# A change to a kernel

A Trainium2 kernel in Tile. Each change is traced through the code before it is run; then its result is given, and at the end why.

## The inputs

From the reference program:

~~~python
D_MODEL = 1024
BATCH = 1
SEQ = 256
DEPTH = 2
MIX_WIDTH = D_MODEL
GDN_HEADS = 4
GDN_HEAD_DIM = 128
GDN_WIDTH = GDN_HEADS * GDN_HEAD_DIM
GDN_CONV = 4
GDN_CHUNK = 64
NSA_HEADS = 8
NSA_KV_HEADS = 2
NSA_HEAD_DIM = 64
NSA_WIDTH = NSA_HEADS * NSA_HEAD_DIM
NSA_KV_WIDTH = NSA_KV_HEADS * NSA_HEAD_DIM
CMP_LEN = 32
CMP_STRIDE = 16
CMP_HIDDEN = 2 * NSA_HEAD_DIM
SEL_BLOCK = 64
N_SELECT = 16
WINDOW = 512
Q_BLOCK = 128
ROPE_THETA = 500000.0
ROT_DIM = NSA_HEAD_DIM // 4
D_FF = 2816
N_ADA = 9
NORM_EPS = 1e-6
IN_SIZES = (3 * GDN_WIDTH, GDN_WIDTH, GDN_HEADS, GDN_HEADS,
            NSA_WIDTH, NSA_KV_WIDTH, NSA_KV_WIDTH, NSA_KV_WIDTH,
            NSA_KV_WIDTH, NSA_KV_WIDTH, NSA_KV_WIDTH, 3 * NSA_HEADS)
IN_WIDTH = sum(IN_SIZES)
N_MIXERS = 2
N_META = 16
BLOCK = 128
EPS = 1e-6
NEG_INF = -1e30
FOX_HEADS = 16
FOX_HEAD_DIM = D_MODEL // FOX_HEADS
FOX_IN = 3 * D_MODEL + FOX_HEADS
FOX_FORGET_BIAS = 2.0
HG_HEADS = 8
HG_KEY_DIM = 128
N_GROUPS = 4
TOP_K = 2
def setup_inputs(seed=0):
    out = dict(first_inputs(seed))
    for name, value in second_inputs(seed + 1).items():
        if name != "x":
            out[name + "_2"] = value
    return out
def setup_inputs(seed=0):
    import zlib
    import numpy as np
    out = dict(_drawn_inputs(seed))
    spreads = {}
    factors = {'norm_g': 2.789,
     'gdn_norm_g': 5.031,
     'cmp_pe_k': 4.696,
     'nsa_norm_g': 4.081,
     'fox_norm_2': 3.613,
     'fox_b_f_2': 2.75,
     'fox_q_norm_2': 4.021,
     'fox_k_norm_2': 7.068,
     'hg_norm_2': 3.996,
     'hg_b_f_2': 64.0,
     'hg_lb_logits_2': 2.976,
     'hg_o_norm_2': 14.468,
     'moe_b_grp_2': 23.765,
     'moe_b_rt_2': 16.221,
     'moe_norm_2': 6.003}
    for name, (base, spread) in spreads.items():
        noise = np.random.default_rng([zlib.crc32(name.encode()), seed]).standard_normal(out[name].shape)
        drawn = base * np.exp(spread * noise) if base else spread * noise
        out[name] = jnp.asarray(drawn.astype(out[name].dtype))
    for name, factor in factors.items():
        out[name] = (out[name] * factor).astype(out[name].dtype)
    return out
~~~

## The kernel

This version passes the check below. Parts that the changes do not touch are left out, as marked.

~~~python
import math
from contextlib import ExitStack
import numpy as np
import concourse.bass as bass
from concourse import mybir
F32 = mybir.dt.float32
F32R = mybir.dt.float32r
BF16 = mybir.dt.bfloat16
I32 = mybir.dt.int32
AF = mybir.ActivationFunctionType
OP = mybir.AluOpType
AX = mybir.AxisListType
PSUM = bass.MemoryType.PSUM
P = 128
T1 = 256
T2 = 272
D = 1024
KD = 8
EPS = 1e-6
LN_EXP = "natural_log_exp_and_others"
class Ring:
    def __init__(self, *pools):
        self.slots, self.at = [p for p, n in pools for _ in range(n)], 0
    def next(self):
        p = self.slots[self.at]
        self.at = (self.at + 1) % len(self.slots)
        return p
class Kernel:
    def __init__(self, tc, I, ctx):
        self.tc, self.nc, self.I, self.ctx = tc, tc.nc, I, ctx
        ep = ctx.enter_context
        self.cp = ep(tc.tile_pool(name="const", bufs=1))
        self.hp = ep(tc.tile_pool(name="h", bufs=1))
        self.tp = ep(tc.tile_pool(name="t", bufs=2))
        self.pp = ep(tc.tile_pool(name="ps", bufs=2, space=PSUM))
        self.ahead, self.parts, self.soon, self.sums = [], [], None, {}
        self.uid = 0
    def name(self, s):
        self.uid += 1
        return f"{s}_{self.uid}"
    def tile(self, pool, shape, dt=F32, tag=None, bufs=None):
        kw = {} if bufs is None else {"bufs": bufs}
        return pool.tile(list(shape), dt, name=self.name(tag), tag=tag, **kw)
    def bank(self, tag, bufs=2):
        return self.tile(self.pp, [P, 512], F32, tag=tag, bufs=bufs)
    def pool(self, st, name, n, **kw):
        return st.enter_context(self.tc.tile_pool(name=self.name(name), bufs=n, reuse_waits="tile", **kw))
    def buffers(self, st, raws, ws=0):
        self.raw1 = self.pool(st, "raw", raws), raws
        self.raws = Ring(self.raw1)
        if ws:
            self.split_buffers(st, ws)
    def split_buffers(self, st, ws):
        self.w1 = (self.pool(st, "wh", ws), self.pool(st, "wl", ws)), ws
        self.ws = Ring(self.w1)
    def more(self, st, raws, ws=0):
        new = lambda n, b: self.pool(st, n, b, side="right")
        if raws:
            self.raws = Ring((new("rawx", raws), raws), self.raw1)
        if ws:
            self.ws = Ring(((new("whx", ws), new("wlx", ws)), ws), self.w1)
        st.callback(self.less)
    def less(self):
        self.raws, self.ws = Ring(self.raw1), Ring(self.w1)
    def tables(self, s):
        return self.tc.keep_in_program_order(self.nc.scalar.preload_act_table_set(s)).ins
    def load(self, src, cols):
        return self.ahead.pop(0) if self.ahead else self.fetch(src, cols)
    def fetch(self, src, cols):
        t = self.tile(self.raws.next(), [P, 2048], tag="raw")
        self.fetched = self.nc.sync.dma_start(t[:, :cols], src).ins
        return t[:, :cols]
    def load_ahead(self, srcs):
        self.ahead = [self.load(s, c) for s, c in srcs]
    def consts(self, pool):
        nc, I = self.nc, self.I
        self.cols = [self.tile(p, I[f"cols{b}"].shape, tag="cols") for b, p in enumerate((pool, self.cp))]
        self.cstt = {b: self.tile(p, I[f"cst{b}"].shape, tag=f"cst{b}") for b, p in ((0, pool), (4, self.cp), (1, pool))}
        nc.scalar.dma_start(self.cols[0], I["cols0"])
        self.ones = self.tile(self.cp, [P, P], tag="ones")
        nc.vector.memset(self.ones, 1.0)
        self.eps = self.tile(self.cp, [P, 1], tag="eps")
        nc.vector.memset(self.eps, EPS)
        self.onec = self.ones[:, 0:1]
        self.eps2 = self.tile(self.cp, [P, 1], tag="eps2")
        nc.vector.memset(self.eps2, EPS * EPS)
        self.qsc = self.tile(self.cp, [P, 1], tag="qsc")
        nc.vector.memset(self.qsc, -0.5 * math.log(P))
    def more_consts(self, pool):
        nc, I = self.nc, self.I
        nc.sync.dma_start(self.cols[1], I["cols1"])
        for b in self.cstt:
            nc.sync.dma_start(self.cstt[b], I[f"cst{b}"])
        self.masks(pool, "caus")
        self.sutri = self.tile(self.cp, [P, P], BF16, tag="sutrib")
        self.onesb = self.tile(self.cp, [P, P], BF16, tag="onesb")
        nc.vector.tensor_copy(self.sutri, self.cst("sutri"))
        nc.vector.memset(self.onesb, 1.0)
    def masks(self, pool, key):
        nc = self.nc
        self.identb = self.tile(pool, [P, P], BF16, tag="identb")
        self.caus = self.tile(pool, [P, P], BF16, tag="causb")
        nc.vector.tensor_copy(self.identb, self.cst("ident"))
        nc.vector.tensor_copy(self.caus, self.cst(key))
    def col(self, key, n=1):
        return self.lcol(key, 0, n)
    def split_w(self, raw, n, engine=None):
        nc = self.nc
        if self.parts:
            return self.parts.pop(0)
        return self.new_parts(raw, n, engine)
    def new_parts(self, raw, n, engine=None):
        nc = self.nc
        wh, wl = (self.tile(p, [P, 1024], F32R, tag="w") for p in self.ws.next())
        nc.scalar.activation(wh[:, :n], raw, AF.Copy)
        (engine or nc.vector).tensor_sub(wl[:, :n], raw, wh[:, :n])
        return wh, wl
    def split_ahead(self, srcs, n=None):
        ws = [self.load(s, c) for s, c in srcs]
        todo = [w[:, a:a + 1024] for w in ws for a in range(0, w.shape[1], 1024)]
        self.ahead, self.parts = ws + self.ahead, [self.split_w(w, 1024) for w in todo[:n]]
    def mm3(self, ps, raw, nk, h, T, k0=0, first=True, last=True, engine=None):
        self.products(ps, self.split_w(raw, nk * P, engine), 0, nk, h, T, k0, first, last)
    def products(self, ps, w, w0, nk, h, T, k0=0, first=True, last=True):
        nc = self.nc
        (wh, wl), (hh, hl) = w, h
        for k in range(nk):
            a, b = (t[:, (w0 + k) * P:(w0 + k + 1) * P] for t in (wh, wl))
            nc.tensor.matmul(ps[:, :T], a, hh[:, k0 + k, :T], start=first and k == 0, stop=False)
            nc.tensor.matmul(ps[:, :T], a, hl[:, k0 + k, :T], start=False, stop=False)
            nc.tensor.matmul(ps[:, :T], b, hh[:, k0 + k, :T], start=False, stop=last and k == nk - 1)
    def ss_begin(self):
        self.ss = self.bank("e", 1)
    def ss_add(self, xk, k, T):
        nc = self.nc
        sq = self.tile(self.tp, [P, T2], tag="sq")
        nc.scalar.activation(sq[:, :T], xk, AF.Square)
        nc.tensor.matmul(self.ss[:, :T], self.ones, sq[:, :T], start=k == 0, stop=k == KD - 1)
    def ss_slow(self, xk, k, T, scale=1.0, key="ss"):
        nc, sums = self.nc, self.sums
        if k == 0:
            sums[key] = self.tile(self.tp, [P, T2], tag="rstd")[:, :T]
        sq = self.tile(self.tp, [P, T2], tag="sq")[:, :T] if k else sums[key]
        nc.scalar.activation(sq, xk, AF.Square, scale=scale)
        if 0 < k < KD - 1:
            nc.gpsimd.tensor_add(sums[key], sums[key], sq)
        if k >= KD - 2:
            nc.tensor.matmul(getattr(self, key)[:, :T], self.ones, sums[key] if k < KD - 1 else sq,
                             start=k < KD - 1, stop=k == KD - 1)
    def rstd(self, T, n=D):
        nc = self.nc
        r = self.tile(self.tp, [P, T2], tag="rstd")
        nc.scalar.activation(r[:, :T], self.ss[:, :T], AF.Ln, bias=self.eps, scale=1.0 / n)
        self.scaled = nc.scalar.activation(r[:, :T], r[:, :T], AF.Exp, scale=-0.5).ins
        return r
    def norm_split(self, x, r, gs, shift, T):
        nc = self.nc
        hh = self.tile(self.hp, [P, KD, T2], F32R, tag="hh")
        hl = self.tile(self.hp, [P, KD, T2], F32R, tag="hl")
        for k in range(KD):
            t = self.tile(self.tp, [P, T2 + 16], tag="nrm")
            nc.vector.scalar_tensor_tensor(t[:, :T], x[:, k, :T], gs[:, k:k + 1], r[:, :T], op0=OP.mult, op1=OP.mult)
            if shift is None:
                nc.scalar.activation(hh[:, k, :T], t[:, :T], AF.Copy)
                last = nc.vector.tensor_sub(hl[:, k, :T], t[:, :T], hh[:, k, :T])
            else:
                self.shifted = nc.scalar.activation(hh[:, k, :T], t[:, :T], AF.Identity, bias=shift[:, k:k + 1]).ins
                last = nc.vector.scalar_tensor_tensor(hl[:, k, :T], t[:, :T], shift[:, k:k + 1], hh[:, k, :T],
                                                      op0=OP.add, op1=OP.subtract)
        self.normed = last.ins
        return hh, hl
    def ada_begin(self, pool):
        nc = self.nc
        self.cs = self.tile(pool, [P, D], tag="cs")
        nc.sync.dma_start(self.cs, self.I["c"].partition_broadcast(P))
        nc.scalar.activation(self.cs, self.cs, AF.Silu)
        self.mod = [self.tile(pool, [P, 72], tag=f"mod{l}") for l in range(2)]
    def ada(self, l, t):
        nc = self.nc
        w = self.fetch(self.I["ada_w"][l, t], 2048)
        m = self.mod[l][:, 2 * t:2 * t + 2]
        for i in range(2):
            wi = w[:, i * D:(i + 1) * D]
            nc.vector.tensor_tensor_reduce(wi, wi, self.cs, scale=1.0, scalar=0.0, op0=OP.mult, op1=OP.add,
                                           accum_out=m[:, i:i + 1])
        nc.vector.tensor_add(m, m, self.lcol("ada_b", l, 72)[:, 2 * t:2 * t + 2])
    def fill_plan(self, items, steps):
        self.fill_items, self.fill_n, self.fill_steps, self.fill_at = list(items), len(items), steps, 0
    def fill(self):
        self.fill_at += 1
        while self.fill_items and (self.fill_n - len(self.fill_items)) * self.fill_steps < self.fill_at * self.fill_n:
            with self.tc.issue_after(self.normed):
                self.ada(*self.fill_items.pop(0))
    def fill_rest(self):
        while self.fill_items:
            self.ada(*self.fill_items.pop(0))
    def mod_vec(self, l, i):
        nc = self.nc
        m = self.mod[l]
        gs = self.tile(self.tp1, [P, KD], tag="gs")
        o, g = (3 * i + 1) * 8, self.lcol("norm_g", 3 * l + i, 8)
        for a in range(0, KD, 2):
            nc.vector.scalar_tensor_tensor(gs[:, a:a + 2], m[:, o + a:o + a + 2], 1.0, g[:, a:a + 2],
                                           op0=OP.add, op1=OP.mult)
        return gs, m[:, 3 * i * 8:(3 * i + 1) * 8], m[:, (3 * i + 2) * 8:(3 * i + 3) * 8]
    def ffn(self, l, i, h, x, gate, final=None):
        nc, I = self.nc, self.I
        T = T1
        with ExitStack() as st:
            fp = st.enter_context(self.tc.tile_pool(name=self.name("ffn"), bufs=1, reuse_waits="tile"))
            ah = self.tile(fp, [P, 22, T], F32R, tag="ah")
            al = self.tile(fp, [P, 22, T], F32R, tag="al")
            lead = []
            for f in range(22):
                if (l, i, f) == (0, 0, 0):
                    lead = [(self.bank("ab"[a % 2]), w) for a, w in enumerate(self.lead)]
                    for k in range(KD):
                        for ps, w in lead:
                            self.products(ps, w, k, 1, h, T, k, k == 0, k == KD - 1)
                if lead:
                    g, u = (lead.pop(0)[0] for _ in range(2))
                else:
                    w = self.load(I["ffn_w_in"][l, i, f], 2048)
                    if self.soon and f == 4:
                        with self.tc.issue_after(self.fetched):
                            self.soon()
                        self.soon = None
                    g, u = self.bank("a"), self.bank("b")
                    with ExitStack() as sw:
                        if (l, i) == (0, 0):
                            sw.enter_context(self.tc.issue_after(self.normed))
                            sw.enter_context(self.tc.issue_after(self.shifted))
                        self.mm3(g, w[:, 0:1024], KD, h, T)
                        self.mm3(u, w[:, 1024:2048], KD, h, T)
                s = self.tile(self.tp1, [P, T], tag="silu")
                nc.scalar.activation(s, g[:, :T], AF.Silu)
                nc.vector.tensor_mul(s, s, u[:, :T])
                nc.scalar.activation(ah[:, f, :], s, AF.Copy)
                nc.vector.tensor_sub(al[:, f, :], s, ah[:, f, :])
                self.fill()
            self.tables(LN_EXP)
            hg = self.tile(self.tp1, [P, KD], tag="hg")
            nc.vector.tensor_scalar_mul(hg, gate, 0.5)
            self.ss_begin()
            if final is not None:
                self.ss2 = self.bank("c")
            for m in range(KD):
                ps = self.bank("a")
                for hf in range(2):
                    w = self.load(I["ffn_w_out"][l, i, m, hf], 1408)
                    for k0, nk in ((0, 6), (6, 5)):
                        self.mm3(ps, w[:, k0 * P:(k0 + nk) * P], nk, (ah, al), T, hf * 11 + k0,
                                 hf + k0 == 0, hf == 1 and k0 == 6)
                nc.vector.scalar_tensor_tensor(x[:, m, :T], ps[:, :T], hg[:, m:m + 1], x[:, m, :T], op0=OP.mult, op1=OP.add)
                self.ss_slow(x[:, m, :T], m, T)
                if final is not None:
                    g = final[:, m:m + 1]
                    self.ss_slow(x[:, m, :T], m, T, g, "ss2")
                    nc.vector.tensor_scalar_mul(x[:, m, :T], x[:, m, :T], g)
                self.fill()
    def rope_tables(self, pool):
        nc = self.nc
        cosF = self.tile(pool, [P, T1], tag="cosF")
        sinF = self.tile(pool, [P, T1], tag="sinF")
        with self.tc.tile_pool(name="rope", bufs=1) as rp:
            pi = self.tile(rp, [P, T1], I32, tag="pi")
            nc.sync.dma_start(pi, self.I["pos"].partition_broadcast(P))
            ang = self.tile(rp, [P, T1], tag="ang")
            nc.vector.tensor_copy(ang, pi)
            nc.vector.tensor_scalar_mul(ang, ang, self.col("invf"))
            for dst, turn in ((sinF, 0.0), (cosF, 0.25)):
                n = self.tile(rp, [P, T1], tag="turns")
                r = self.tile(rp, [P, T1], tag="angr")
# ... lines 274 to 284 left out
    def cst(self, key, n=P):
        b, o = CST[key]
        return self.cstt[b][:, o:o + n]
    def block_consts(self, b, pool):
        t = self.tile(pool, self.I[f"cst{b}"].shape, tag=f"cst{b}")
        self.tc.keep_in_program_order(self.nc.scalar.dma_start(t, self.I[f"cst{b}"]))
        self.cstt[b] = t
    def mm(self, out, lhsT, rhs, start=True, stop=True):
        return self.nc.tensor.matmul(out, lhsT, rhs, start=start, stop=stop)
    def lcol(self, key, l, n):
        b, o = COLS[key]
        return self.cols[b][:, o + l * n:o + (l + 1) * n]
    def mix(self, l, h, x, gate, cosF, sinF):
        nc, I, mm, tile, bank = self.nc, self.I, self.mm, self.tile, self.bank
        T = T1
        TT, STT, TS, ACT = (nc.vector.tensor_tensor, nc.vector.scalar_tensor_tensor,
                            nc.vector.tensor_scalar, nc.scalar.activation)
        ident, ones = self.cst("ident"), self.ones
        with ExitStack() as st:
# ... lines 304 to 314 left out
            def project(i):
                key = order[i]
                if i % 2 == 0:
                    n = min(2, len(order) - i) * 1024
                    proj["w"] = self.load(I["mix_w_in"][l, i // 2][:, :n], n)
                w = proj["w"][:, (i % 2) * 1024:(i % 2) * 1024 + 1024]
                ps = bank("a")
                self.mm3(ps, w, KD, h, T)
                return ps
# ... lines 324 to 349 left out
            def late(*a, **kw):
                with self.tc.issue_after(pin):
                    ACT(*a, **kw)
            sg = tile(mp, [P, 2, 32], tag="sg")
# ... lines 354 to 357 left out
            def gdn():
# ... lines 359 to 383 left out
                for a in range(4):
# ... lines 385 to 390 left out
                    late(r, ss, AF.Ln, bias=self.eps)
                    ACT(r, r, AF.Exp, scale=-0.5, bias=self.qsc if a < 2 else 0.0)
                    v = qkv[:, 2 * a:2 * a + 2, :].rearrange("p a b -> p (a b)")
                    nc.vector.tensor_mul(v, v, r)
# ... lines 395 to 399 left out
                for p in range(2):
# ... lines 401 to 403 left out
                    R = bank("b")
# ... lines 405 to 414 left out
                for p in range(2):
# ... lines 416 to 419 left out
                    R = bank("b")
# ... lines 421 to 423 left out
                    L = bank("c")
                    for hd in range(4):
                        mm(L[:, hd * P:(hd + 1) * P], qkv[:, 4 + hd, cs], kb[:, hd, :])
                    LT = tile(gp, [P, 4, P], tag="LT", bufs=2)
# ... lines 428 to 439 left out
                def scores(p):
                    cs = slice(p * P, (p + 1) * P)
                    at = bank("b")
                    for hd in range(4):
                        mm(at[:, hd * P:(hd + 1) * P], qkv[:, 4 + hd, cs], qkv[:, hd, cs])
                    attn[p] = decT[:, 4 * p:4 * p + 4, :]
                    TT(attn[p], v4(at), attn[p], op=OP.mult)
                    TT(qkv[:, 0:4, cs], qkv[:, 0:4, cs], eg[:, 4 * p:4 * p + 4, :], op=OP.mult)
                def by_token(p):
                    cs = slice(p * P, (p + 1) * P)
                    kps, vps = bank("b"), bank("c")
                    for hd in range(4):
                        nc.tensor.transpose(kps[:, hd * P:(hd + 1) * P], qkv[:, 4 + hd, cs], ident)
                        nc.tensor.transpose(vps[:, hd * P:(hd + 1) * P], qkv[:, 8 + hd, cs], ident)
                    kbg, kg, vb = (tile(self.lp, [P, 4, P], tag=s, bufs=2) for s in ("kbg", "kg", "vb"))
                    bc = lambda c: c.unsqueeze(2).to_broadcast([P, 4, P])
                    TT(kbg, v4(kps), bc(kbs[:, 4 * p:4 * p + 4]), op=OP.mult)
                    TT(kg, v4(kps), bc(kgs[:, 4 * p:4 * p + 4]), op=OP.mult)
                    TT(vb, v4(vps), bc(sg[:, p, 0:4]), op=OP.mult)
                    tok[p] = (kbg, kg, vb)
                along = {1: lambda: scores(0), 2: lambda: scores(1), 3: lambda: by_token(0), 4: lambda: by_token(1)}
                for lv in range(1, 6):
                    for p in range(2):
                        CT = tile(gp, [P, 4, P], tag="CT", bufs=2)
# ... lines 464 to 467 left out
                        X = tile(gp, [P, 4, P], tag="X", bufs=2)
# ... lines 469 to 482 left out
                S = tile(self.lp, [P, 4, P], tag="S")
# ... lines 484 to 493 left out
                for ch in range(4):
# ... lines 495 to 509 left out
                    if ch < 3:
# ... lines 511 to 513 left out
                        if ch == 0:
                            nc.vector.tensor_copy(f4(S), sp)
                        else:
                            for hd in range(4):
                                e = eg[:, 4 * p + hd, o + 63:o + 64]
                                STT(S[:, hd, :], S[:, hd, :], e, sp[:, hd * P:(hd + 1) * P], op0=OP.mult, op1=OP.add)
            steps, left = gdn(), [GDN_MAX]
            def beside(n):
                for _ in range(n):
                    if left[0]:
                        left[0] -= 1
                        next(steps)
            attention = self.nsa(l, nm, jp, project, nsa, sg, cosF, sinF, beside)
            js.close()
# ... lines 528 to 543 left out
            done = 0
            for n, _ in enumerate(steps):
                if n in ATT:
                    attend(done)
# ... lines 548 to 564 left out
            def out(c, hf):
                w = self.load(I["mix_w_out"][l, c, hf], 2048)
                for a in range(2):
                    parts = self.split_w(w[:, a * 1024:(a + 1) * 1024], 1024)
                    for b in range(2):
                        self.products(acc[2 * a + b], parts, 4 * b, 4, (yh, yl), T, 4 * hf, hf == 0, hf == 1)
                        if hf:
                            m = 4 * c + 2 * a + b
                            STT(x[:, m, :T], acc[2 * a + b][:, :T], gate[:, m:m + 1], x[:, m, :T], op0=OP.mult, op1=OP.add)
                            self.ss_slow(x[:, m, :T], m, T)
# ... lines 575 to 583 left out
    def nsa(self, l, mp, jp, project, nsa, sg, cosF, sinF, beside):
        nc, I, mm, tile, bank = self.nc, self.I, self.mm, self.tile, self.bank
        T = T1
        TT, STT, ACT = nc.vector.tensor_tensor, nc.vector.scalar_tensor_tensor, nc.scalar.activation
        ident = self.cst("ident")
        KC, VC, KS, VS, KW, VW = range(6)
        def rope(c):
            ps = bank("d", 1)
            mm(ps[:, :T], self.cst("rot"), nsa[:, c, :])
            t = tile(jp, [P, T], tag="rt", bufs=2)
            TT(t, ps[:, :T], sinF, op=OP.mult)
            TT(nsa[:, c, :], nsa[:, c, :], cosF, op=OP.mult)
            TT(nsa[:, c, :], nsa[:, c, :], t, op=OP.add)
        def inputs(c):
            ps = project(17 + c)
            ACT(nsa[:, c, :], ps[:, :T], AF.Copy, scale=0.125 if c >= 6 else 1.0)
            if c not in (VC, VS, VW):
                rope(c)
            beside(STEPS[0])
# ... lines 603 to 605 left out
        for s, c in enumerate((KC, VC)):
# ... lines 607 to 611 left out
            A = tile(jp, [P, 16, 30], tag="cmpA")
# ... lines 613 to 631 left out
        KB = tile(jp, [P, 30], tag="KB")
# ... lines 633 to 637 left out
        E = tile(jp, [P, 4, 32], tag="cmpE")
# ... lines 639 to 644 left out
        VB = tile(mp, [P, 8, 64], tag="VB")
# ... lines 646 to 656 left out
        PC = tile(jp, [P, 2, 4, 32], tag="PC")
# ... lines 658 to 685 left out
        PT = tile(mp, [P, T], tag="PTc")
# ... lines 687 to 730 left out
    def fox(self, norm, x, xs):
        nc, I, mm, tile, bank = self.nc, self.I, self.mm, self.tile, self.bank
        T = T2
        TT, STT, ACT = nc.vector.tensor_tensor, nc.vector.scalar_tensor_tensor, nc.scalar.activation
        ident, ones = self.cst("ident"), self.ones
        BL = [(0, 16), (16, P), (16 + P, P)]
        with ExitStack() as st:
            self.split_buffers(st, 4)
            op = self.pool(st, "foxo", 1)
# ... lines 740 to 772 left out
            def project(j):
                qk = []
                for i, nm in enumerate("qkv"):
# ... lines 776 to 781 left out
                    if i < 2:
# ... lines 783 to 788 left out
                        ACT(r[:, :T], r[:, :T], AF.Exp, scale=-0.5)
                        STT(t, ps[:, :T], gq if i == 0 else self.col("fox_k"), r[:, :T], op0=OP.mult, op1=OP.mult)
                        qk.append(t)
                    else:
                        ACT(t, ps[:, :T], AF.Copy)
                        vp = bank("e", 1)
# ... lines 795 to 844 left out
    def out_proj(self, l, w_dram, h, x):
        nc, T = self.nc, T2
        self.ss_begin()
        self.lgp = self.bank("d", 1)
        for m in range(KD):
            if m % 2 == 0:
                w = self.load(w_dram[m // 2], 2048)
            ps = self.bank("a")
            self.mm3(ps, w[:, (m % 2) * 1024:(m % 2) * 1024 + 1024], KD, h, T)
            nc.vector.tensor_add(x[:, m, :], ps[:, :T], x[:, m, :])
            self.route_add(l, m, x)
    def decay_bounds(self, pool):
        nc, ACT, TT = self.nc, self.nc.scalar.activation, self.nc.vector.tensor_tensor
        lb, l1, nbf = (self.tile(self.rp, [P, 8], tag=t) for t in ("lb", "l1", "nbf"))
        e0, e1, s = (self.tile(pool, [P, 8], tag=t) for t in ("lbe0", "lbe1", "lbs"))
# ... lines 860 to 874 left out
    def before_experts(self, xs):
        self.rawx = self.pool(xs, "rawx", RAWX, side="right"), RAWX
    def hgrn(self, x, xs):
        nc, I, mm, tile, bank = self.nc, self.I, self.mm, self.tile, self.bank
        T = T2
        TT, STT, TS, ACT = (nc.vector.tensor_tensor, nc.vector.scalar_tensor_tensor,
# ... lines 881 to 883 left out
        with ExitStack() as st:
# ... lines 885 to 892 left out
            r = self.rstd(T)
            with self.tc.issue_after(self.scaled):
                self.split_ahead([(I["hg_w_in"][0], 2048)], 1)
            h = self.norm_split(x, r, self.col("hg_n", KD), None, T)
            def project(u):
                if u % 2 == 0:
                    cur["w"] = self.load(I["hg_w_in"][u // 2], 2048)
                ps = bank("a")
                self.mm3(ps, cur["w"][:, (u % 2) * 1024:(u % 2) * 1024 + 1024], KD, h, T,
                         engine=nc.gpsimd if u % 8 == HG_POOL else None)
                return ps
            lb, l1, nbf = self.decays
            bf = self.col("hg_bf", 8)
            BL = [(0, C0), (C0, P), (C0 + P, P)]
# ... lines 907 to 909 left out
            def silu(out, ps):
                t = tile(gp, [P, T], tag="hs", bufs=2)
                ACT(t, ps, AF.Exp, scale=-1.0)
                ACT(t, t, AF.Ln, bias=self.onec)
                ACT(t, t, AF.Exp, scale=-1.0)
                TT(out, ps, t, op=OP.mult)
# ... lines 916 to 994 left out
            def heads(pr, f, k, b, q, sg, vts):
# ... lines 996 to 1000 left out
                for lv, hb in enumerate((64, 32, 16, 8, 4, 2, 1, 0)):
                    n = 64 if hb else P
                    s4 = bank("b")[:, 0:4 * n].rearrange("p (a b) -> p a b", a=4)
                    t0 = C0
                    if hb:
                        t0 = 0 if hb < C0 else C0
                        W = tile(gp, [P, 2, T], tag="hW", bufs=2)[:, :, t0:]
                        level(W, hb, slice(t0, T), f, k, b, q)
                        if t0 == 0:
                            nc.gpsimd.tensor_copy(W0[:, :, lv - 2, :], W[:, :, 0:C0])
                    for i in range(2):
                        for c in range(2):
                            o = s4[:, 2 * i + c, :]
                            cs = slice(C0 - t0 + c * P, C0 - t0 + (c + 1) * P)
                            if hb:
                                mm(o.rearrange("p (n c) -> p n c", c=hb), W[:, i, cs],
                                   W[:, i, cs].rearrange("p (n w c) -> p n w c", w=2, c=hb)[:, :, 1, :])
                            else:
                                mm(o, k[:, i, C0 + c * P:C0 + (c + 1) * P], q[:, i, C0 + c * P:C0 + (c + 1) * P])
                    if hb >= 16:
                        for r in range(0, P, 2 * hb):
                            ACT(pm[r:r + hb, :, r + hb:r + 2 * hb], s4[r:r + hb, :, r // 2:r // 2 + hb], AF.Copy)
                    elif hb:
                        half = lambda a: a.rearrange("p a (n w c) -> p a n w c", w=2, c=hb)[:, :, :, 1, :]
                        full = lambda a: a.rearrange("p a (n c) -> p a n c", c=hb)
                        nc.vector.copy_predicated(half(pm), full(msk(lv, 64)), full(s4))
                    else:
                        nc.vector.copy_predicated(pm, msk(lv, P), s4)
                for i in range(2):
# ... lines 1030 to 1055 left out
                    nc.vector.tensor_sub(ol[:, hd, :], r, oh[:, hd, :])
            with self.tc.issue_after(self.scaled):
                nxt = inputs(0)
            for pr in range(4):
# ... lines 1060 to 1066 left out
    def routers(self, pool):
        nc = self.nc
        self.wr = self.tile(pool, [P, 2, KD, 36], tag="wr")
        self.tc.keep_in_program_order(nc.scalar.dma_start(self.wr, self.I["moe_w_rt"]))
    def router_gains(self):
        nc = self.nc
        for l in range(2):
            for k in range(KD):
                nc.vector.tensor_scalar_mul(self.wr[:, l, k, :], self.wr[:, l, k, :], self.lcol("moe_n", l, KD)[:, k:k + 1])
    def route_add(self, l, m, x):
        nc, T = self.nc, T2
        xm = x[:, m, :]
        if m == 0:
            big = [self.tile(self.hp, [P, KD, T2], F32R, tag=t).rearrange("p a b -> p (a b)") for t in ("hh", "hl")]
# ... lines 1081 to 1083 left out
        y = self.tile(self.tp, [P, T2 + 16], tag="nrm")
# ... lines 1085 to 1087 left out
        if m % 4 == 0:
            self.tk = self.tk + [self.bank(t) for t in "cbb"] if m else [self.bank(t) for t in "bbc"]
        tk, c = self.tk[m // 4 * 3:], slice((m % 4) * P, (m % 4 + 1) * P)
        for a in range(2):
# ... lines 1092 to 1094 left out
        if m == 3:
            self.xg = self.tile(self.rp, [P, KD, 4, 64], tag="xg")
# ... lines 1097 to 1099 left out
    def route(self, l, mp):
        nc, I, mm, tile, bank = self.nc, self.I, self.mm, self.tile, self.bank
        T = T2
        TT, STT, TS, ACT = (nc.vector.tensor_tensor, nc.vector.scalar_tensor_tensor,
# ... lines 1104 to 1108 left out
        R = {}
# ... lines 1110 to 1128 left out
        def top(v, n, key, tag, oh=None, same=OP.is_equal):
            m, c = t3(1, tag + "m")[:, :, 0], t3(1, tag + "c")[:, :, 0]
            oh = t3(n, tag + "o") if oh is None else oh
            nc.vector.tensor_reduce(m, v, axis=AX.X, op=OP.max)
            TT(oh, v, bc(m, n), op=OP.is_equal)
            TT(oh, oh, row(key, n), op=OP.mult)
            nc.vector.tensor_reduce(c, oh, axis=AX.X, op=OP.max)
            TT(oh, oh, bc(c, n), op=same)
            return m, oh
# ... lines 1138 to 1145 left out
        def rows(b):
            for a in range(3):
                hi, lo = (t[a][b] if a == 2 else t[a][:, b * 512:(b + 1) * 512] for t in xt)
                src = self.tk[3 * b + 2][:, 0:P] if a == 2 else self.tk[3 * b + a] if b else self.half[:, a, :]
                y = t3(P, "ry", r=1)[:, 0, :] if a == 2 else spare[:, a, :]
                ACT(y, src, AF.Copy, scale=rcol[:, a:a + 1])
                ACT(hi, y, AF.Copy)
                nc.gpsimd.tensor_sub(lo, y, hi)
# ... lines 1154 to 1158 left out
        E = tile(mp, [P, 6, 32], tag="rE")
# ... lines 1160 to 1165 left out
        for i in range(3):
            for i2 in range(i + 1):
                n = TB[i2][1]
                before = sutri8.rearrange("p a b -> p (a b)") if i2 == 2 else self.sutri if i2 == i else self.onesb
                mm(rk[:, i * 32:i * 32 + 32], before[:n], mb[:n, i2, :], i2 == 0, i2 == i)
        for i, (s0, n) in enumerate(TB):
# ... lines 1172 to 1251 left out
    def moe(self, l, x, ahead, done):
        with ExitStack() as st:
            pool = lambda n, b=1: self.tc.tile_pool(name=self.name(n), bufs=b, reuse_waits="tile")
            self.mp = st.enter_context(pool("moe"))
            with ExitStack() as xs:
                self.raws = Ring(self.rawx, self.raw1, (self.pool(xs, "rawy", RAWY, side="right"), RAWY))
                xs.callback(self.less)
                with pool("route") as rp:
                    R, pt, last, rest = self.route(l, rp)
                    up = self.up_products(l, R)
                    gs, end = up(0, pt=pt)
                    with self.tc.issue_after(end.ins), self.tc.issue_after(self.gathered):
                        rest()
                with pool("exp") as ep:
                    self.experts(l, x, R, up, gs, ep, ahead, done)
    def select(self, R, b):
        nc, i256 = self.nc, self.cst("i256", 256)
        pt = self.tile(self.mp, [P, 3, 256], F32R, tag="pt")
        for a in range(3):
            nc.vector.tensor_scalar(pt[:, a, :], i256, R["kb"][:, a, b:b + 1], None, op0=OP.is_equal)
            last = nc.vector.scalar_tensor_tensor(pt[:, a, :], i256, R["kb"][:, 3 + a, b:b + 1], pt[:, a, :],
                                                  op0=OP.is_equal, op1=OP.add)
        return pt, last
    def pair(self):
        return self.bank("d", 1), self.bank("e", 1)
    def by_token(self, ps, k, sel):
        for i in range(2):
            for a in range(2):
                self.mm(ps, self.xt[i][a][:, k * P:(k + 1) * P], sel[:, a, :], i + a == 0, False)
        r = slice(k % 4 * 32, k % 4 * 32 + 16)
        for i in range(2):
            self.mm(ps, self.xt[i][2][k // 4][r], sel[r, 2, :], False, i == 1)
    def up_products(self, l, R):
# ... lines 1285 to 1287 left out
        def gather(b, pt, k):
            ps = bank("de"[k % 2], 1)
            self.by_token(ps[:, 0:256], k, pt)
            t = self.xg[:, k]
            out = t.rearrange("p e s -> p (e s)")
            if k % 2:
                self.gathered = nc.vector.tensor_copy(out, ps[:, 0:256]).ins
            else:
                ACT(out, ps[:, 0:256], AF.Copy)
            xg[b, k] = t
# ... lines 1298 to 1318 left out
    def experts(self, l, x, R, up, gs, mp, ahead, done):
        nc, I, mm, tile, bank = self.nc, self.I, self.mm, self.tile, self.bank
        T = T2
        TT, STT, TS, ACT = (nc.vector.tensor_tensor, nc.vector.scalar_tensor_tensor,
# ... lines 1323 to 1325 left out
        def down(e, aT):
            Y = bank("b")
# ... lines 1328 to 1343 left out
        def combine(ys, m, ps=None):
            ps = ps or self.pair()
            n = 2 * len(ys)
            for j, (y, q) in enumerate((y[p], y[2]) for y in ys for p in range(2)):
                for i in range(2):
                    r = slice(64 * i, 64 * i + 64)
                    mm(ps[i][:, :T], y[r, m * P:(m + 1) * P], q[r], j == 0, j == n - 1)
            for i in range(2):
                TT(x[:, m + 4 * i, :], ps[i][:, :T], x[:, m + 4 * i, :], op=OP.add)
        groups = [2] * 15 + [1, 1]
        ys, prev = [], self.act(gs)
        for e in range(1, 32):
            gs, _ = up(e, todo)
            ys.append(down(e - 1, prev))
            prev = self.act(gs)
            if len(ys) == groups[0]:
                todo = [lambda m=m, ys=ys: combine(ys, m) for m in range(4)]
                ys = []
                groups.pop(0)
        for t in todo:
            t()
        with self.tc.issue_after(self.acted):
            self.tables(LN_EXP)
        ys = [down(31, prev)]
        self.raws = Ring(self.raw1)
        self.load_ahead(ahead)
        for m, t in enumerate(("aa", "cc", "db", "eb")):
            combine(ys, m, [bank(s, 1 if s in "de" else 2) for s in t])
        self.ss = bank("a")
        done()
        n = RAW - len(ahead)
        self.raws = Ring((self.rawx[0], 8 - n), (self.raw1[0], n))
        self.overflow(l, x, R, done)
    def act(self, gs):
        nc, mp = self.nc, self.mp
        ps = self.bank("c")
        for f in range(4):
            nc.tensor.transpose(ps[:, f * P:(f + 1) * P], gs[:, f * P:(f + 1) * P], self.cst("ident"))
        pv = ps.rearrange("p (f s) -> p f s", f=4)
        a = self.tile(mp, [P, 4, 64], tag="aT")
        self.acted = nc.scalar.activation(a, pv[:, :, 0:64], AF.Silu).ins
        nc.vector.tensor_mul(a, a, pv[:, :, 64:128])
        return a
    def overflow(self, l, x, R, done):
        nc, I, mm, tile, bank, mp = self.nc, self.I, self.mm, self.tile, self.bank, self.mp
        T = T2
        TT, TS = nc.vector.tensor_tensor, nc.vector.tensor_scalar
# ... lines 1391 to 1393 left out
        with self.tc.For_i(0, cnt, 1) as j:
# ... lines 1395 to 1416 left out
            G, Y = bank("a"), bank("b")
# ... lines 1418 to 1436 left out
            for m in range(4):
                ps = self.pair()
                for i in range(2):
                    r = slice(64 * i, 64 * i + 64)
                    mm(ps[i][:, :T], y[r, m * P:(m + 1) * P], q[r])
                for i in range(2):
                    TT(x[:, m + 4 * i, :], ps[i][:, :T], x[:, m + 4 * i, :], op=OP.add)
            nc.vector.tensor_scalar_add(R["ok"], R["ok"], -64.0)
            done()
            self.tables(LN_EXP)
COLS = {}
CST = {}
RAW = 6
AHEAD = 2
HG_AHEAD = 3
RAWX = 7
RAWY = 5
MIX_RAW = 1
MIX_W = 1
LEAD = (1, 2)
FILL_LAG = 10
STEPS = (1, 2)
GDN_MAX = 9
ATT = (4, 10)
HG_POOL = 7
WARM = 30
YB = 2
TB = [(0, P), (P, P), (2 * P, 16)]
MAGIC = 12582912.0
TWO_PI = (6.28125, 0.0019350051879882812, 3.019916050561733e-07)
NEG = -1e30
def constants():
    t = np.arange(P)
    same = (t[:, None] // 64) == (t[None, :] // 64)
    le = t[:, None] <= t[None, :]
    parts = {b: [] for b in range(6)}
    n = {b: 0 for b in range(6)}
    def add(key, a, b=2):
        CST[key] = (b, n[b])
        n[b] += a.shape[1]
        parts[b].append(a.astype(np.float32))
# ... lines 1478 to 1513 left out
    add("H16", h16.reshape(P, 80), 3)
    rowc = lambda v: np.broadcast_to(np.asarray(v, np.float64)[None, :], (P, len(v)))
    add("desc4", rowc(4 - np.arange(4)))
    add("desc32", rowc(32 - np.arange(32)))
# ... lines 1518 to 1521 left out
    add("sid", 64 * np.arange(32)[None, :] + (t % 64)[:, None] + 1)
    return {f"cst{b}": np.ascontiguousarray(np.concatenate(p, 1)) for b, p in parts.items()}
def layout(inputs):
    A = {}
    f = lambda a: np.ascontiguousarray(np.asarray(a))
    colv = ([], [])
    def col(key, a, b=1):
        COLS[key] = b, sum(c.shape[1] for c in colv[b])
        colv[b].append(np.asarray(a))
# ... lines 1531 to 1548 left out
    cat = lambda fn: np.concatenate([fn(l) for l in L2], 1)
    g = {k: np.asarray(v) for k, v in inputs.items()}
    col("conv", cat(lambda l: g["gdn_conv_w"][l].reshape(4, 12, P).transpose(2, 1, 0).reshape(P, 48)), 0)
    rows = lambda v: np.broadcast_to(v[None, :], (P, v.shape[0]))
# ... lines 1553 to 1555 left out
    col("nsa_g", cat(lambda l: np.tile(g["nsa_norm_g"][l], 2)[:, None]), 0)
# ... lines 1557 to 1573 left out
    for i, ix in enumerate(idx):
        src = g["mix_w_in"][:, :, small if ix is None else ix].reshape(2, KD, P, -1).transpose(0, 2, 1, 3)
        wi[:, i, :, :, :src.shape[-1]] = src
    A["mix_w_in"] = f(wi.reshape(2, 14, 2, P, 1024).transpose(0, 1, 3, 2, 4).reshape(2, 14, P, 2048))
# ... lines 1578 to 1584 left out
    col("fox_q", np.tile(g["fox_q_norm_2"][0], 2)[:, None])
    col("fox_k", np.tile(g["fox_k_norm_2"][0], 2)[:, None])
# ... lines 1587 to 1614 left out
def program(tc, I, out):
    with ExitStack() as ctx:
        K = Kernel(tc, I, ctx)
        nc = tc.nc
        xp = ctx.enter_context(tc.tile_pool(name="x", bufs=1))
        x = K.tile(xp, [P, KD, T2], tag="x")
        x1 = x[:, :, 16:]
        some = lambda l, a, b: [(l, t) for t in range(a, b)]
        xp2 = ctx.enter_context(tc.tile_pool(name="c2", bufs=1))
        with ExitStack() as ctx1:
            rp = ctx1.enter_context(tc.tile_pool(name="rope_t", bufs=1))
            K.tp1 = ctx1.enter_context(tc.tile_pool(name="t1", bufs=2))
            plan = {(0, 0): some(0, 8, 32), (0, 2): some(0, 32, 36) + some(1, 0, 12),
                    (1, 0): some(1, 12, 32), (1, 2): some(1, 32, 36)}
            K.buffers(ctx1, 3, 2)
            for subs in ([(0, 0)], [(0, 1)], [(0, 2), (1, 0)], [(1, 1)], [(1, 2)]):
                with ExitStack() as st:
# ... lines 1632 to 1637 left out
                        K.consts(rp)
                        cosF, sinF = K.rope_tables(rp)
                        K.tables(LN_EXP)
                        K.ss_begin()
                        for k in range(KD):
                            K.ss_add(x1[:, k, :], k, T1)
                        lead = K.lead = []
                        for t in range(4):
                            K.ada(0, 4 + t)
                            K.ada(0, t)
                            if t in LEAD:
                                w = K.fetch(I["ffn_w_in"][0, 0, LEAD.index(t)], 2048)
                                lead += [K.new_parts(w[:, a:a + 1024], 1024, nc.gpsimd) for a in (0, 1024)]
                    for l, i in subs:
                        if mixer:
                            K.split_ahead([(I["mix_w_in"][l, 0], 2048)])
                        elif (l, i) != (0, 0):
                            K.split_ahead([(I["ffn_w_in"][l, i // 2, f], 2048) for f in range(AHEAD)])
                        gs, shift, gate = K.mod_vec(l, i)
                        h = K.norm_split(x1, K.rstd(T1), gs, shift, T1)
                        K.fill_plan(plan.get((l, i), []), 28)
                        if (l, i) == (0, 0):
                            K.tables("silu_and_others")
                            K.fill_at, K.fill_steps = -FILL_LAG, 28 - FILL_LAG
                            K.soon = lambda: (K.more_consts(rp), nc.sync.dma_start(x[:, :, 0:16], I["meta"]))
                        if mixer:
                            K.mix(l, h, x1, gate, cosF, sinF)
                        else:
                            K.ffn(l, i // 2, h, x1, gate, K.col("final", KD) if (l, i) == (1, 2) else None)
                        K.fill_rest()
                        if (l, i) == (0, 2):
                            with tc.issue_after(K.normed):
                                K.router_gains()
                    if subs[0] == (1, 1):
                        rm = K.tile(xp2, [P, 16], tag="rm")
                        sq = K.tile(K.tp, [P, T2], tag="sq")[:, 0:P]
                        nc.scalar.activation(sq.rearrange("p (k t) -> p k t", k=KD), x[:, :, 0:16], AF.Square)
                        ss = K.bank("c")
                        for k in range(KD):
                            K.mm(ss[:, 0:16], K.ones, sq[:, 16 * k:16 * k + 16], k == 0, k == KD - 1)
                        nc.scalar.activation(rm, ss[:, 0:16], AF.Ln, bias=K.eps, scale=1.0 / D)
                        nc.scalar.activation(rm, rm, AF.Exp, scale=-0.5)
                    if subs[0] == (0, 0):
                        K.block_consts(2, xp2)
                        K.routers(xp2)
        K.buffers(ctx, RAW)
        K.rp = ctx.enter_context(tc.tile_pool(name="rows", bufs=1))
        r1 = K.rstd(T1)
        r = K.tile(K.tp, [P, T2], tag="rstd")
        nc.vector.tensor_copy(r[:, 0:16], rm)
        rt = r[:, 16:]
        u = K.tile(K.tp, [P, T2], tag="sq")[:, :T1]
# ... lines 1690 to 1693 left out
        def first():
            h = K.norm_split(x, r, K.col("fox_n", KD), None, T2)
            for k in range(KD):
                nc.vector.tensor_mul(x1[:, k, :], x1[:, k, :], r1[:, :T1])
            return h
        def squares():
            for i in range(KD):
                k = i // 2 + i % 2 * 4
                K.ss_add(x[:, k, :], k, T2)
        def store():
            for m in range(4):
                nc.sync.dma_start(out[:, m::4, :], x[:, m::4, 16:])
        with ExitStack() as xs:
            K.fox(first, x, xs)
            K.moe(0, x, [(I["hg_w_in"][u], 2048) for u in range(HG_AHEAD)], squares)
        with ExitStack() as xs:
            K.hgrn(x, xs)
            K.moe(1, x, [], store)
def kernel(**inputs):
# ... lines 1713 to 1715 left out
    A = layout(inputs)
    nc = bacc.Bacc("TRN2", target_bir_lowering=False, num_devices=1)
    I = {k: nc.dram_tensor(f"in_{k}", v.shape, mybir.dt.from_np(v.dtype), kind="ExternalInput").ap() for k, v in A.items()}
    out = nc.dram_tensor("out_0", (P, KD, T1), F32, kind="ExternalOutput").ap()
    with tile.TileContext(nc, schedule_with_timeline_sim=True) as tc:
        program(tc, I, out)
    r = run_bass_kernel_spmd(nc, [{f"in_{k}": v for k, v in A.items()}], core_ids=[0])
    y = r.results[0]["out_0"]
    return np.ascontiguousarray(y.transpose(2, 1, 0).reshape(1, T1, D))
~~~

## The check

Each version is built for the chip and then run in the instruction-level simulator with its race detector on. The run must end, and the outputs must be finite and agree with the reference within bounds. A version can fail by a data race, a semaphore race, a deadlock, NaN or inf, wrong values, a read of memory that it has not written, or a refusal by the build. The simulator fills memory that was never written with NaN and refuses most reads of bytes that still belong to an earlier tile. Tile gives a tile its slot at its first write; tiles of one tag take their slots in the order in which the code first writes them, while other ready work may be reordered; a deadlock over slots is found when the kernel is built.

## Change 1, to the kernel above

~~~diff
--- before.py
+++ after.py
@@ -184,8 +184,8 @@
             nc.vector.tensor_tensor_reduce(wi, wi, self.cs, scale=1.0, scalar=0.0, op0=OP.mult, op1=OP.add,
                                            accum_out=m[:, i:i + 1])
         nc.vector.tensor_add(m, m, self.lcol("ada_b", l, 72)[:, 2 * t:2 * t + 2])
-    def fill_plan(self, items, steps):
-        self.fill_items, self.fill_n, self.fill_steps, self.fill_at = list(items), len(items), steps, 0
+    def fill_plan(self, items, steps, lag=0):
+        self.fill_items, self.fill_n, self.fill_steps, self.fill_at = list(items), len(items), steps, -lag
     def fill(self):
         self.fill_at += 1
         while self.fill_items and (self.fill_n - len(self.fill_items)) * self.fill_steps < self.fill_at * self.fill_n:
@@ -234,7 +234,7 @@
                         self.mm3(u, w[:, 1024:2048], KD, h, T)
                 s = self.tile(self.tp1, [P, T], tag="silu")
                 nc.scalar.activation(s, g[:, :T], AF.Silu)
-                nc.vector.tensor_mul(s, s, u[:, :T])
+                self.mid = nc.vector.tensor_mul(s, s, u[:, :T]).ins
                 nc.scalar.activation(ah[:, f, :], s, AF.Copy)
                 nc.vector.tensor_sub(al[:, f, :], s, ah[:, f, :])
                 self.fill()
@@ -1454,7 +1454,8 @@
 MIX_RAW = 1
 MIX_W = 1
 LEAD = (1, 2)
-FILL_LAG = 10
+FILL_LAG = {(0, 0): 12, (0, 2): 0, (1, 0): 0, (1, 2): 0}
+X = 0
 STEPS = (1, 2)
 GDN_MAX = 9
 ATT = (4, 10)
@@ -1655,18 +1656,17 @@
                             K.split_ahead([(I["ffn_w_in"][l, i // 2, f], 2048) for f in range(AHEAD)])
                         gs, shift, gate = K.mod_vec(l, i)
                         h = K.norm_split(x1, K.rstd(T1), gs, shift, T1)
-                        K.fill_plan(plan.get((l, i), []), 28)
+                        K.fill_plan(plan.get((l, i), []), 30 - FILL_LAG[l, i] if (l, i) in plan else 30, FILL_LAG.get((l, i), 0))
                         if (l, i) == (0, 0):
                             K.tables("silu_and_others")
-                            K.fill_at, K.fill_steps = -FILL_LAG, 28 - FILL_LAG
                             K.soon = lambda: (K.more_consts(rp), nc.sync.dma_start(x[:, :, 0:16], I["meta"]))
                         if mixer:
                             K.mix(l, h, x1, gate, cosF, sinF)
                         else:
                             K.ffn(l, i // 2, h, x1, gate, K.col("final", KD) if (l, i) == (1, 2) else None)
                         K.fill_rest()
-                        if (l, i) == (0, 2):
-                            with tc.issue_after(K.normed):
+                        if (l, i) == (1, 2):
+                            with tc.issue_after(K.mid):
                                 K.router_gains()
                     if subs[0] == (1, 1):
                         rm = K.tile(xp2, [P, 16], tag="rm")
~~~

### Trace

1. The hunks, in order.
 - `fill_plan` gains `lag=0` and starts `self.fill_at` at `-lag`. It decides when the `ada` items are emitted; those write columns `2t:2t+2` of `mod0`/`mod1` (tile [P, 72]).
 - In `ffn`, `self.mid` records the VectorE `tensor_mul` on `s`. No buffer changes.
 - `FILL_LAG` becomes a dict keyed by (l, i), with 12 for (0, 0) and 0 otherwise. `X = 0` is new.
 - The `fill_plan` call passes steps `30 - FILL_LAG[l, i]` for planned pairs and 30 otherwise, with the lag as third argument. The override of `fill_at`/`fill_steps` for (0, 0) is removed.
 - `router_gains` moves from after (0, 2) to after (1, 2), under `issue_after(K.mid)`. It touches `wr` (tag "wr", [P, 2, 8, 36]).

2. Lookups. `plan` has keys (0,0), (0,2), (1,0), (1,2), and the `FILL_LAG` dict has the same four. `FILL_LAG[l, i]` is evaluated only when `(l, i) in plan`; the third argument uses `.get(..., 0)`. No KeyError is possible for (0,1) or (1,1). The old name `FILL_LAG` as an integer has no remaining printed use. `X` has no printed reader.

3. Who reads which columns of `mod`. `mod_vec(l, i)` gives shift from columns 24i..24i+7, gs from 24i+8..24i+15 and gate from 24i+16..24i+23. Since `ada(l, t)` writes 2t and 2t+1, sub-layer i needs t = 12i..12i+3 for shift, 12i+4..12i+7 for scale and 12i+8..12i+11 for gate. In `mod_vec`, gate is returned only as a slice, so its bytes are first read later, for i = 0 and 2 in `ffn` at `nc.vector.tensor_scalar_mul(hg, gate, 0.5)`. That line stands after the 22-trip f loop and before the 8-trip m loop. Each f trip and each m trip calls `self.fill()` once: 22 calls before `hg`, 30 in all.

4. Plan (0, 0): n = 24 items, t = 8..31, steps 18, `fill_at` from -12. Calls 1 to 12 give `fill_at` up to 0, and `0 * 18 < 0` is false, so nothing is emitted. Call 13 gives 1: 0 < 24 and 18 < 24 hold, 36 < 24 fails, so two items (t = 8, 9). Call 22 gives 10: k*18 < 240 holds for k up to 13, so 14 items are out, t = 8..21. The gate of (0, 0) needs t = 8..11, which are all emitted before `hg`. Call 30 gives 18: k*18 < 432 up to k = 23, all 24. The lower layer's first mod_vec needs t = 0..7, which the `for t in range(4)` loop with `K.ada(0, 4 + t)` and `K.ada(0, t)` supplies. This pair closes.

5. Plan (0, 2): n = 16, the items being t = 32..35 of layer 0, then t = 0..11 of layer 1; steps 30, lag 0. The gate needs layer 0, t = 32..35, the first four. Call 22: k*30 < 352 for k up to 11, so 12 items are out. The gate is complete. The shift and scale for i = 2 need t = 24..31, from plan (0, 0). Closed by `K.fill_rest()` for the earlier set and by the count here for the gate.

6. Plan (1, 0): n = 20, t = 12..31 of layer 1. Its own gate needs t = 8..11, which belong to plan (0, 2), and its `fill_rest` runs before `mod_vec(1, 0)`. The mixer (1, 1) needs t = 12..23, and (1, 2) needs t = 24..31 for shift and scale; `fill_rest` after (1, 0) emits whatever remains. Nothing here depends on the rate.

7. Plan (1, 2): n = 4, t = 32..35 of layer 1, lag 0, steps now 30. The gate needs t = 32, 33, 34, 35, columns 64..71, so every item of the plan must be out by call 22. Does the slower rate still manage it?
 - Call 1: `fill_at` = 1; 0 < 4 holds, 30 < 4 fails. One item, t = 32.
 - Call 8: 30 < 32 holds. Second item, t = 33.
 - Call 16: 60 < 64 holds. Third item, t = 34.
 - Call 22: the test for the fourth is 3 * 30 = 90 < 22 * 4 = 88, false. Three items are out.
 - Call 23: 90 < 92 holds. Fourth item, t = 35, but this call is in the first trip of the m loop.
 With the former steps of 28 the test at call 22 was 84 < 88, true, so the fourth item came out in time.

8. Consequence of step 7. In `ffn(1, 1, ...)` the read `nc.vector.tensor_scalar_mul(hg, gate, 0.5)` takes `mod1[:, 64:72]`, while columns 70 and 71 have no writer yet in program order. Could another writer exist? The printed writers of `mod` are the `accum_out=m[:, i:i + 1]` and the `tensor_add(m, m, ...)` inside `ada`; t = 35 of layer 1 is in no other plan, and `some(1, 32, 36)` is used only here. Could the scheduler lift `ada(1, 35)` above the read? Dependencies follow the order in which the code issues accesses; the later write is a write after read on those columns, so it waits for `hg`. The bad read occurs on every schedule.

9. What those bytes hold. `self.mod` tiles are written piecewise by `ada` alone, so columns 70 and 71 of `mod1` are unwritten since the tile was made. The pool passed to `ada_begin` stands in lines left out, so whether an earlier tile once used the bytes is not visible. Either the simulator sees fresh NaN-filled memory or bytes of an older tile; in both cases the read is of memory this tile never wrote. If it went further, `hg[:, 6:8]` would be bad; trip m = 6 reads it as the scalar of `scalar_tensor_tensor` into `x[:, 6, :T]`, so NaN would spread into x.

10. `K.mid` and `router_gains`. `mid` is set in every f trip, so after (1, 2) it is the multiply of f = 21, a VectorE instruction; `router_gains` issues VectorE `tensor_scalar_mul` with SBUF operands, so the edge runs forward on one queue and forms no cycle. `wr` is loaded by `K.routers(xp2)` after the first subs group, long before, and its printed reader is after this block (`route_add`'s reading lines are partly left out). The `moe_n` column is in `cols[1]`, which lives in `self.cp` and stays open. The scaling still happens once. This place is sound.

11. Space: no tile or pool is added, so no sum changes. No semaphore or PSUM tag is altered; `tables("silu_and_others")` stays where it was.

12. Weighing: lookups, plans (0,0), (0,2), (1,0) and the moved router gains hold. Plan (1, 2) misses by 90 against 88, so the gate's last two columns are expected to be read before their only writer, with certainty. The forecast is a failure by a read of memory that was never written; its other face is NaN met on the way, if the NaN fill is what the run reports.

Verdict before the run: it reads memory that it has not written, or goes out of bounds (chance of passing: 3 in 100).

### Result

The version read memory that it had not written, or went out of bounds.

~~~text
RuntimeError: Attempt to read data for sbuf tensor mod1_10_103 (id: 9) accessed memory that's partially uninitialized
~~~

## Trying a fix

Step 7 found it: in plan (1, 2) the fourth item fails 90 < 88 at call 22. The message's `mod1_10_103` is the `mod1` tile of step 8, "partially uninitialized" in columns 70 and 71. The repair must emit all four items before `hg`.

~~~diff
--- before.py
+++ after.py
@@ -1657,5 +1657,6 @@
                         gs, shift, gate = K.mod_vec(l, i)
                         h = K.norm_split(x1, K.rstd(T1), gs, shift, T1)
-                        K.fill_plan(plan.get((l, i), []), 30 - FILL_LAG[l, i] if (l, i) in plan else 30, FILL_LAG.get((l, i), 0))
+                        lag = FILL_LAG.get((l, i), 0)
+                        K.fill_plan(plan.get((l, i), []), (28 if (l, i) == (1, 2) else 30) - lag, lag)
                         if (l, i) == (0, 0):
                             K.tables("silu_and_others")
~~~

With 28 steps the fourth item of (1, 2) meets 84 < 88 at call 22, in the last f trip and so before `hg`. The other plans keep their new pace, which steps 4 to 6 found sufficient. No tile is added. What remains is a fault hidden behind this one, such as the moved `router_gains` meeting a left-out line; its printed order and queue edge look sound, so a pass is likely. Chance of passing: 91 in 100.

The patched version passed the check.

The run confirms that the uninitialized read is gone and that the moved `router_gains` passes with it; the patched version was not run on a chip. The patch cures the fault by putting the missing writer before `hg`. It gives up the new steps of 30 for (1, 2) alone. There is no call to spare: at call 21, 84 < 84 is false, so the fourth item comes out only at call 22, the last one before `hg`. No other printed plan needs mending.

## Why change 1 failed

The rule comes from the code: the gate's read follows program order, so each of its columns needs a writer issued before the `hg` line, and a later writer can only wait for that read. Before the change, the steps of 28 brought the fourth item out at the last f trip, just before that read. A chip would be harmed too, since `hg` would take whatever bytes lay there and scale the last two slices added to `x`.

The trace in hindsight. Step 7 decided it, and step 8 followed the count to the read. A recount of plans (0, 0), (0, 2) and (1, 2) gives the same figures as the trace: 14, 12 and 3 items out by call 22. Step 9 left open whether the bytes were fresh or an older tile's; the message says uninitialized, which settles that the read had no full write behind it. Step 10 placed the `moe_n` column in `cols[1]`, though its own `col` line is left out. Step 10 is false where it gives `wr` a printed reader after this block: apart from `router_gains` itself, no line that reads `wr` is printed. The patched version keeps the moved `router_gains` and passes, which supports that step.

To carry over. When a change alters the rate or lag at which deferred writes are issued between loop trips, count for each plan how many are out at the last call before the first read, with the strict comparison worked exactly; the smallest plan may be the one that misses.
